# A change to a kernel

A Trainium2 kernel in raw Bass. Each change is traced through the code before it is run; then its result is given, and at the end why.

## The inputs

From the reference program:

~~~python
D_MODEL = 1024
BATCH = 1
SEQ = 128
DEPTH = 2
DEC_BATCH = 1
DEC_SEQ = 512
PAST_LEN = 128
GRID_W = 64
HY_W = 256
HY_ORDER = 2
N_BANDS = 8
POS_EMB = 1 + 2 * N_BANDS
FILT_HID = 64
N_HEADS = 8
Q_LORA = 256
KV_LORA = 128
NOPE_DIM = 64
ROPE_DIM = 32
V_DIM = 64
ROPE_BASE = 10000.0
Q_BLOCK = 128
FN_GROUPS = 4
FN_GROUP_W = 64
FN_W = FN_GROUPS * FN_GROUP_W
N_BRANCH = 3
D_FF = 2816
EPS = 1e-6
IN_COLS = 3 * HY_W + Q_LORA + KV_LORA + ROPE_DIM + FN_W + N_BRANCH * D_MODEL
kernel_name = 'hybrid_hyena_mla_fnet_diffusion_step'
_drawn_inputs = setup_inputs
def setup_inputs(seed: int = 0) -> dict:
    key = jax.random.key(seed)
    ks = jax.random.split(key, 32)
    f32 = jnp.float32
    def nrm(k, shape, scale=1.0):
        return jax.random.normal(k, shape, f32) * scale
    D = D_MODEL
    return {
        'x_prompt': nrm(ks[0], (BATCH, SEQ, D)),
        'x_sample': nrm(ks[1], (DEC_BATCH, DEC_SEQ, D)),
        'cache_ckv': nrm(ks[2], (DEC_BATCH, DEPTH, PAST_LEN, KV_LORA)),
        'cache_krope': nrm(ks[3], (DEC_BATCH, DEPTH, PAST_LEN, ROPE_DIM)),
        'c': nrm(ks[4], (DEC_BATCH, D)),
        'c_ctx': nrm(ks[5], (D,)),
        'w_ada': nrm(ks[6], (DEPTH, D, 9 * D), 0.5 * D ** -0.5),
        'b_ada': nrm(ks[7], (DEPTH, 9 * D), 0.01),
        'norm_g': 1.0 + nrm(ks[8], (DEPTH, 3, D), 0.05),
        'w_ffn_up': nrm(ks[9], (DEPTH, 2, D, 2 * D_FF), D ** -0.5),
        'w_ffn_down': nrm(ks[10], (DEPTH, 2, D_FF, D), D_FF ** -0.5),
        'w_in': nrm(ks[11], (DEPTH, D, IN_COLS), D ** -0.5),
        'hy_conv_w': nrm(ks[12], (DEPTH, 3, 3 * HY_W), 3 ** -0.5),
        'hy_conv_b': nrm(ks[13], (DEPTH, 3 * HY_W), 0.01),
        'hy_filt_w1': nrm(ks[14], (DEPTH, POS_EMB, FILT_HID), POS_EMB ** -0.5),
        'hy_filt_b1': nrm(ks[15], (DEPTH, FILT_HID), 0.1),
        'hy_filt_w2': nrm(ks[16], (DEPTH, FILT_HID, FILT_HID), FILT_HID ** -0.5),
        'hy_filt_b2': nrm(ks[17], (DEPTH, FILT_HID), 0.1),
        'hy_filt_w3': nrm(ks[18], (DEPTH, FILT_HID, 2 * HY_ORDER * HY_W), FILT_HID ** -0.5),
        'hy_skip': nrm(ks[19], (DEPTH, HY_ORDER, HY_W), 0.5),
        'w_hy_out': nrm(ks[20], (DEPTH, HY_W, D), HY_W ** -0.5),
        'q_norm_g': 1.0 + nrm(ks[21], (DEPTH, Q_LORA), 0.05),
        'w_qb': nrm(ks[22], (DEPTH, Q_LORA, N_HEADS * (NOPE_DIM + ROPE_DIM)), Q_LORA ** -0.5),
        'kv_norm_g': 1.0 + nrm(ks[23], (DEPTH, KV_LORA), 0.05),
        'w_kvb': nrm(ks[24], (DEPTH, KV_LORA, N_HEADS * (NOPE_DIM + V_DIM)), KV_LORA ** -0.5),
        'w_mla_o': nrm(ks[25], (DEPTH, N_HEADS * V_DIM, D), (N_HEADS * V_DIM) ** -0.5),
        'w_fnet': nrm(ks[26], (DEPTH, FN_W, D), FN_W ** -0.5),
        'w_out': nrm(ks[27], (DEPTH, D, D), D ** -0.5),
        'final_g': 1.0 + nrm(ks[28], (D,), 0.05),
    }
def setup_inputs(seed=0):
    import zlib
    import numpy as np
    out = dict(_drawn_inputs(seed))
    spreads = {}
    factors = {'cache_ckv': 8.0,
     'cache_krope': 8.0,
     'b_ada': 3.813,
     'hy_conv_b': 23.735,
     'hy_filt_b1': 6.957,
     'hy_filt_b2': 5.897,
     'q_norm_g': 8.0}
    for name, (base, spread) in spreads.items():
        noise = np.random.default_rng([zlib.crc32(name.encode()), seed]).standard_normal(out[name].shape)
        drawn = base * np.exp(spread * noise) if base else spread * noise
        out[name] = __import__('jax').numpy.asarray(drawn.astype(out[name].dtype))
    for name, factor in factors.items():
        out[name] = (out[name] * factor).astype(out[name].dtype)
    return out
~~~

## The kernel

This version passes the check below. Parts that the changes do not touch are left out, as marked.

~~~python
import math
from contextlib import ExitStack
from itertools import accumulate
import numpy as np
import concourse.bass as bass
import concourse.mybir as mybir
F32 = mybir.dt.float32
F32R = mybir.dt.float32r
ALU = mybir.AluOpType
ACT = mybir.ActivationFunctionType
AX = mybir.AxisListType
P = 128
D = 1024
KT = D // P
TL, TC = 512, 128
T = TL + TC
TH = T // 2
DEPTH = 2
PAST = 128
HYW = 256
NB = 8
FHID = 64
HEADS = 8
NOPE, ROPE, VD = 64, 32, 64
QK = NOPE + ROPE
KEYS = T + PAST
# ... lines 27 to 34 left out
for _n, _w in [("conv", 24), ("skip", 4), ("q_g", 2), ("kv_g", 1), ("b1", 1), ("b2", 1),
               ("w1", FHID), ("w2", 2 * FHID), ("ckv", PAST), ("w3", 4 * HYW)]:
# ... lines 37 to 40 left out
ADA_TILES = 72
CST = {}
_at = 0
for _n, _w in [("decay", 5 * HYW), ("rope", TL), ("ident", P), ("ones", P), ("eps", 1), ("final_g", KT),
# ... lines 45 to 49 left out
HALVES = [[(0, TH, 0)], [(TH, TL, 0), (TL, T, 1)]]
TOKEN_COLS = [(0, 0), (P, 0), (TH - P, TH - 2 * P)]
SEGMENTS = [(0, 0, TH, 0, TH, 0), (1, 0, TL - TH, TH, TL, 0), (1, TL - TH, TH, TL, T, 1)]
GROUPS = [(0, 0, TL), (1, TL, T)]
# ... lines 54 to 59 stand in the diff
PREPARED = {5: 0, 8: 1, 11: 2, 14: 3, 17: 4, 20: 5}
CATCH_UP = [p + 1 for p in PREPARED]
def with_tables(kinds, gap):
    return [each for i, kind in enumerate(kinds) for each in [kind] + [gap] * (i in PREPARED)]
KINDS = with_tables(LAYER_KINDS, "prepare") + LAYER_KINDS
LAYER_AT = [0, len(KINDS) - len(LAYER_KINDS)]
TABLE_OF = {KINDS.index("kept", LAYER_AT[l]) + i: t for l in range(DEPTH) for i, t in enumerate(TABLE_ORDER)}
PREPARE_OF = dict(zip([p for p, kind in enumerate(KINDS) if kind == "prepare"], PREPARED.values()))
# ... lines 68 to 74 stand in the diff
            [0, 0, 2, 2, 1, 1, 1, 1] + [0] * 4 + [1] * 8 + [0] * 4 + [1] * 6 + [1, 1, 0, 0]]
ADA_LAYER = ADA_PLAN[0] + [0] * (len(LAYER_KINDS) - 2 * len(FFN_KINDS)) + ADA_PLAN[1]
# ... lines 77 to 86 left out
def head_order():
    order = []
    for n in range(5 * HEADS + 2):
# ... lines 90 to 96 stand in the diff
        if n >= 2:
            order += [("T", n - 2)] + [("F", 0)] * (n != 2)
            if n % 5 == 1:
                order += [("P", (n - 2) // 5)] + [("F", 0)] * (n not in (6, 11, 16, 21))
        if n % 10 == 1 and n < 5 * HEADS:
            order.append(("V", n // 10))
    order += [("F", 0)] * 2
    done, first, fills, out, busy = {}, {}, 0, [], []
    for at, (what, n) in enumerate(order):
        if what == "F":
# ... lines 107 to 110 left out
        elif what == "Q" and n % 2 == 0:
# ... lines 112 to 114 left out
        elif what == "P":
            busy.append((order.index(("T", 5 * n + 3)), at))
    rounds, splits, last = {}, {}, 0
    for panel in range(2, 18):
# ... lines 119 to 124 left out
        split = last + 2
        for a, b in busy:
            if a <= split < b:
                split = b
# ... lines 129 to 131 left out
    for at, (what, n) in enumerate(order):
# ... lines 133 to 157 left out
    def __call__(self, sem, k=1):
# ... lines 159 to 162 left out
def program(nc, x, w_ada, w_up, w_down, w_mix, w_qkv, w_gate, w_proj, w_out, tables, small, cst_in, cvec, feats, par,
            w_first, c_cols, y_out, ckv_out, krope_out):
    ctx = ExitStack()
    with ctx:
        def sem(name):
            return ctx.enter_context(nc.semaphore(name))
# ... lines 169 to 176 left out
        (h, raw, whi), at = place(base, ("h", [P, KT, T], F32), ("raw", [P, SLOTS, PANEL], F32), ("whi", [P, SLOTS, PANEL], F32R))
        (wlo,), _ = place(base + 4 * KT * T, ("wlo", [P, SLOTS, PANEL], F32R))
        SM0 = at
        (smh, sml, cs_t, pr, ada, gm), at = place(
            at, ("small_hi", [P, NSM], F32R), ("small_lo", [P, NSM], F32R), ("constants", [P, NCST], F32),
            ("params", [P, NPAR], F32), ("ada_t", [P, DEPTH * ADA_TILES, 2], F32), ("norm_scale", [P, 24, 2], F32))
        (stat, rs, rr, lrs, lrr, inv), at = place(
            at, ("softmax_stats", [P, 16], F32), ("rms", [P, 8], F32), ("inv_rms", [P, 8], F32),
            ("low_rms", [P, 16], F32), ("low_inv_rms", [P, 16], F32), ("inv_l1", [P, 8], F32))
# ... lines 186 to 188 left out
        (xh, xl), at = place(X0, ("x_hi", [P, 8, T], F32R), ("x_lo", [P, 8, T], F32R))
        N0 = at
        (nh, nl), at = place(N0, ("n_hi", [P, KT, T], F32R), ("n_lo", [P, KT, T], F32R))
# ... lines 192 to 207 left out
        (qa, kvr, krr), A0 = place(W0, ("q_low", [P, 2, T], F32), ("kv_low", [P, T], F32), ("k_rope_h2", [P, T], F32))
# ... lines 209 to 231 left out
        (uh, ul, art), _ = place(base, ("u_hi", [P, 5, HYW], F32R), ("u_lo", [P, 5, HYW], F32R), ("att_scaled", [P, 3, T], F32))
# ... lines 233 to 236 left out
        (krt0,), _ = place(XL, ("k_rope_tmp", [P, TL], F32))
        (pth, ptl), _ = place(base, ("probs_t_hi", [P, 5, TL], F32R), ("probs_t_lo", [P, 5, TL], F32R))
        (vh, vl, krt), _ = place(SM0, ("v_hi", [P, KEYS], F32R), ("v_lo", [P, KEYS], F32R), ("q_rope_tmp", [P, TL], F32))
        (kh, kl, kh1, kl1, pm, qf, ckh, ckl), end4 = place(
            A0, ("k_hi", [P, KEYS], F32R), ("k_lo", [P, KEYS], F32R), ("k_hi1", [P, KEYS], F32R), ("k_lo1", [P, KEYS], F32R),
            ("probs", [P, 2, T], F32), ("q_f32", [P, T], F32), ("ckv_hi", [P, KEYS], F32R), ("ckv_lo", [P, KEYS], F32R))
        (qh,), _ = place(X0 + 6 * XT, ("q_hi", [P, 2, T], F32R))
        (ql,), _ = place(XL + 6 * XT, ("q_lo", [P, 2, T], F32R))
        gate_out, _ = place(CS0, ("gate_out0", [P, T], F32), ("gate_out1", [P, T], F32))
        (pch, pcl), _ = place(PR0 + 4000, ("ctx_probs_hi", [P, TC], F32R), ("ctx_probs_lo", [P, TC], F32R))
        khs, kls = (kh, kh1), (kl, kl1)
        assert max(end1, end2, end3, end4) <= nc.sbuf_usable_end
        (gb, yc, prod), _ = place(W0, ("gates", [P, 3, 3, T], F32), ("mixed", [P, 2, T], F32), ("branch", [P, T], F32))
        tps = ctx.enter_context(nc.psum_tensor("tile_psum", [P, 2, 2, 512], F32))
        mps = ctx.enter_context(nc.psum_tensor("misc_psum", [P, 2, 2, 512], F32))
        def flat(ps, s):
            return ps[:, s].rearrange("p a b -> p (a b)")
        def halves(ap):
            return ap.rearrange("p (a b) -> p a b", a=2)
# ... lines 256 to 260 left out
        kro = prm("w3", 0, T)
        ident, ones, eps = cst("ident"), cst("ones"), cst("eps")
        scaled = [tn[:, b // 2, b % 2 * TH:(b % 2 + 1) * TH] for b in range(4)]
        sq_half = [sq[:, b * TH:(b + 1) * TH] for b in range(2)]
        ccs = lrs
# ... lines 266 to 271 stand in the diff
        hi_ready, lo_ready = sem("panel_hi_ready"), sem("panel_lo_ready")
        early_in, piece_in = [sem(f"ada_early_in{k}") for k in range(4)], [sem(f"ada_rows_in{k}") for k in range(2)]
# ... lines 274 to 301 left out
        start_tables, fq_kept, fq_in = sem("start_tables_in"), [sem(f"freq_kept{b}") for b in range(4)], [sem(f"freq_in{o}") for o in range(2)]
        freq_ready, spec_hi, spec_ready = sem("y_freq_ready"), sem("spectrum_hi"), sem("spectrum_ready")
# ... lines 304 to 309 stand in the diff
        credit = {q_split.name: 1}
        c_keep = nc.dram_tensor("c_keep", [P, 2, D], F32).ap()
# ... lines 312 to 334 left out
            def misc(self):
                s, self.miscs = self.miscs % 2, self.miscs + 1
                return Slot(s, misc_done[s], misc_free[s], self.due)
        block = ctx.enter_context(nc.Block())
        @block.tensor
        def _(pe):
# ... lines 341 to 362 left out
            def blk(p, b, n=P):
                s = p % SLOTS
                return whi[:, s, b * P:b * P + n], wlo[:, s, b * P:b * P + n]
            def mm3(outs, w, xs, first, last):
                for n, (a, b) in enumerate(((0, 0), (0, 1), (1, 0))):
                    for o, x_ in zip(outs, xs):
                        ins = pe.matmul(o, w[a], x_[b], start=first and n == 0, stop=last and n == 2)
                return ins
            def tile():
                return taken(slots.tile()).s
            def taken(slot):
                pe.wait_ge(slot.free, slot.reusable_at)
                return slot
            def misc_slot():
                return taken(slots.misc())
            def misc():
                return misc_slot().s
# ... lines 380 to 564 left out
            for l in range(DEPTH):
# ... lines 566 to 718 left out
                pe.wait_ge(low_split, due(low_split, 4))
# ... lines 720 to 723 left out
                keys, vals, turned = [None] * HEADS, None, None
                def part_of_gate(f):
# ... lines 726 to 731 left out
                    for k in range(0, 6) if f % 2 == 0 else range(6, KT):
                        if f == 0 or f == 1:
                            pe.wait_ge(back[2 * k // KT], back_at[2 * k // KT])
                        for b, x_ in enumerate((nh, nl)):
                            pe.matmul(out, blk(p, b0 + k)[0], x_[:, k, tok], start=k == 0 and b == 0, stop=False)
                    if f % 2:
                        panel_lo(p)
                        for k in range(KT):
                            ins = pe.matmul(out, blk(p, b0 + k)[1], nh[:, k, tok], start=False, stop=k == KT - 1)
                        ins.then_inc(fill_done, 1)
                        freed[p] = (fill_done, job0 + q + 1)
                for what, n in HEAD_ORDER:
                    h_, qt = n // 5, n % 5
                    s = panel0 + n // 2 * 4
                    if what == "Q":
# ... lines 747 to 749 left out
                        t = taken(slots.head_tile())
                        for k in range(2):
                            ins = mm3([tps[:, t.s, j, 0:TH] for j in range(2)], blk(s, 2 * (n % 2) + k),
# ... lines 753 to 761 stand in the diff
                        vals = m = taken(slots.misc())
# ... lines 763 to 783 stand in the diff
                        pe.wait_ge(prob_ready, due(prob_ready))
                        for kt in range(5 if qt < 4 else 1):
                            ins = pe.transpose(flat(tps, t.s)[:, kt * P:(kt + 1) * P], probs(n)[:, kt * P:(kt + 1) * P], ident)
                        ins.then_inc(t.done, 1)
                    elif what == "P":
                        for t in (turned, vals):
# ... lines 790 to 799 stand in the diff
                all_read(tile_free)
                pe.wait_ge(fill_free, 48 * (l + 1))
# ... lines 802 to 896 left out
        def _(pool):
# ... lines 898 to 902 left out
            for p, kind in enumerate(KINDS):
# ... lines 904 to 909 left out
                if p in PROJ_AT:
# ... lines 911 to 914 left out
                    for c in range(3 * KT):
                        if c == 3 * KT - 4:
                            pool.wait_ge(q_split, 1 + HEADS * (l + 1))
                            gates_kept(0)
                            pool.dma_start(gb[:, 0], g_keep[0]).then_inc(g_in[0], 16)
                        if c == 3 * KT - 1:
                            pool.wait_ge(prob_in, 5 * HEADS * (l + 1))
                            for hl, x_ in enumerate((xh, xl)):
                                pool.dma_start(x_[:, 6:8, :].bitcast(F32), x_keep[hl]).then_inc(x_back, 16)
# ... lines 924 to 938 left out
        def _(act):
# ... lines 940 to 942 left out
            def round_panel():
                p = at[0]
                at[0] += 1
                if p < len(KINDS) and KINDS[p] != "kept":
                    r, cols = p % SLOTS, WIDTH.get(KINDS[p], PANEL)
                    act.wait_ge(loaded[r], 16 * (p // SLOTS + 1))
                    act.activation(whi[:, r, 0:cols], raw[:, r, 0:cols], ACT.Copy).then_inc(hi_ready, 1)
# ... lines 950 to 960 left out
            def misc():
                return seen(slots.misc())
# ... lines 963 to 968 left out
            def root(out, width, m, ready):
                act.activation(halves(out), mps[:, m.s, :, 0:TH], ACT.Sqrt, bias=eps, scale=1.0 / width).then_inc(ready, 1)
            hi_made = [0]
            def token_root(j):
# ... lines 973 to 975 left out
                act.activation(rs[:, 3 * j:3 * j + 3], mps[:, m, 0, 0:6:2], ACT.Sqrt, bias=eps, scale=1.0 / D).then_inc(rms_out, 1)
            def norm_hi(layer, i, j, ks):
                for k in ks:
# ... lines 979 to 981 left out
                    for a, b, g in HALVES[j]:
                        ins = act.activation(nh[:, k, a:b], src[:, a - j * TH:b - j * TH], ACT.Identity,
                                             bias=ada[:, layer * ADA_TILES + 24 * i + k, g:g + 1])
# ... lines 985 to 1018 left out
            def ffn(norm, last):
                for c, n in enumerate(CHUNKS):
                    for i, j in walk(n, first=c == 0):
# ... lines 1022 to 1025 left out
                        act.activation(xh[:, i, tok], hf[:, i % 2, tok], ACT.Copy).then_inc(hid_hi, 1)
# ... lines 1027 to 1037 left out
            def split_hi(out, src, ready=op_hi):
                act.activation(out, src, ACT.Copy).then_inc(ready, 1)
            def sin(n, hidden, inner, z):
                slots.misc()
                act.wait_ge(sin_in, due(sin_in))
                F = slice(0, P if n else FHID)
                act.activation((hidden if n else inner)[F, :], z[F, :], ACT.Sin).then_inc(sin_out, 1)
# ... lines 1045 to 1054 left out
            def first_filter(o, f):
                m = tile()
                if f < 4:
                    if o:
                        act.wait_ge(fq_kept[f], 32)
                    act.activation(fqp[:, f, 1, :], tps[:, m.s, 1, :], ACT.Copy).then_inc(odd_out, 1)
                    first_slots[o, f] = m
                    return
                act.activation(fqo[:, o, :], tps[:, m.s, 0, :], ACT.Copy).then_inc(m.free, 1)
# ... lines 1064 to 1104 left out
            act.activation(ada_rows[:, :], tps[0:2, t.s, 0, :], ACT.Copy).then_inc(t.free, 1)
# ... lines 1106 to 1115 left out
            for l in range(DEPTH):
# ... lines 1117 to 1184 left out
                act.activation(halves(kvr[:, :]), tile2(t), ACT.Copy).then_inc(t.free, 1)
# ... lines 1186 to 1192 left out
                act.activation(halves(krr[FHID:P, :]), tps[FHID:P, t.s, :, 0:TH], ACT.Copy).then_inc(t.free, 1)
# ... lines 1194 to 1197 left out
                act.dma_start(krope_out[l], krr[FHID:FHID + ROPE, TL:T]).then_inc(krope_stored, 16)
# ... lines 1199 to 1202 left out
                def filter_(o, f):
                    m = tile()
                    if f == 4:
                        act.activation(fqs[o][:, f, :], tps[:, m.s, 0, :], ACT.Copy).then_inc(m.free, 1)
                    else:
                        act.activation(fqs[o][:, f + 2, :], tps[:, m.s, 1, :], ACT.Copy).then_inc(odd_out, 1)
# ... lines 1209 to 1218 left out
                def forward(o, f):
# ... lines 1220 to 1222 left out
                    if (o, f) == (1, 2):
                        act.wait_ge(fn_lo[0].free, fn_lo[0].free_at)
                        for hl, x_ in enumerate((xh, xl)):
                            act.dma_start(x_keep[hl], x_[:, 6:8, :].bitcast(F32)).then_inc(x_kept, 16)
# ... lines 1227 to 1229 left out
                def low_sums():
                    m = tile()
                    act.activation(lrs[:, 0:5], tps[:, m.s, 0, 0:10:2], ACT.Sqrt, bias=eps, scale=1.0 / (2 * P))
                    act.activation(lrs[:, 5:10], tps[:, m.s, 0, 10:20:2], ACT.Sqrt, bias=eps, scale=1.0 / P).then_inc(m.free, 1)
# ... lines 1234 to 1243 left out
                def tokens(step):
# ... lines 1245 to 1247 left out
                    for c in range(2):
                        t = tile()
                        split_hi(xh[:, 6 + c, :], flat(tps, t.s)[:, 0:T])
# ... lines 1251 to 1253 left out
                R = slice(NOPE, QK)
                def rotary_keys(k_):
                    split_hi(k_[R, 0:T], kro[R, :], low_hi)
                    split_hi(k_[R, T:KEYS], prm("krope")[R, :], low_hi)
                def inverse(o):
                    if o == 0:
                        act.wait_ge(spec_ready, 10 * l + 5)
                        act.dma_start(nl[:, 0:4, :].bitcast(F32), n_keep[1][:, 0:4]).then_inc(back[0], 16)
                        slots.tile()
                        tile()
# ... lines 1264 to 1270 stand in the diff
                    rotary_keys(kh)
                    slots.tile()
# ... lines 1273 to 1279 left out
                    steps[what](*which)
                def keep_z():
# ... lines 1282 to 1288 stand in the diff
                    act.wait_ge(fill_done, 48 * l + q + 1)
                    if l or q >= 4:
                        act.wait_ge(g_kept[q // 2 % 2], 16 * (12 * l + q // 4))
                    act.activation(gate_out[q // 2 % 2][:, q % 2 * TH:(q % 2 + 1) * TH], tps[:, 1, q % 2, 0:TH], ACT.Copy).then_inc(fill_free, 1)
                for what, n in HEAD_ORDER:
                    h_, qt = n // 5, n % 5
# ... lines 1295 to 1320 stand in the diff
                        if qt < 4:
                            split_hi(pth[:, :, qt * P:(qt + 1) * P], flat(tps, t.s)[:, 0:T].rearrange("p (a t) -> p a t", a=5))
                        else:
                            split_hi(pch[:, :], tps[:, t.s, 0, 0:TC])
                    elif what == "P":
                        t = seen(slots.head_tile())
                        rows = slice((n % 2) * VD, (n % 2 + 1) * VD)
                        split_hi(xh[rows, 2 + n // 2, :], flat(tps, t.s)[rows, 0:T])
                    elif what == "F" and n >= 2 and n % 2 == 0:
# ... lines 1330 to 1351 left out
        def _(dve):
# ... lines 1353 to 1369 left out
            def own(ins):
                ins.then_inc(dve_own, 1)
                dve.wait_ge(dve_own, due(dve_own))
# ... lines 1373 to 1377 left out
            def misc():
                return seen(slots.misc())
            def tile2(t):
                return tps[:, t.s, :, 0:TH]
            def lo_part(out, src, hi, ready, after=None):
                after = op_hi if after is None else after
                dve.wait_ge(after, due(after))
                dve.tensor_tensor(out, src, hi.bitcast(F32), ALU.subtract).then_inc(ready, 1)
            def add_square():
                dve.wait_ge(sq_out, due(sq_out))
                dve.tensor_tensor(acc[:, :], acc[:, :], sq[:, :], ALU.add).then_inc(sq_used, 1)
# ... lines 1389 to 1424 left out
            def finish(j, m):
                seen(m)
                fg = cst("final_g")
                for k in range(KT):
                    hs = h[:, k, j * TH:(j + 1) * TH]
                    dve.scalar_tensor_tensor(out=hs, in0=hs, scalar=fg[:, k:k + 1], in1=mps[:, m.s, 1, 0:TH],
                                             op0=ALU.mult, op1=ALU.mult).then_inc(y_ready, 1)
# ... lines 1432 to 1481 left out
            def update(section, i, j):
                t = tile()
                for m in range(2):
                    for a, b, g in HALVES[j]:
                        hs = h[:, 2 * i + m, a:b]
# ... lines 1487 to 1530 left out
            def ffn(f, norm, m1, last):
                plan = ADA_PLAN[f]
                for c, n in enumerate(CHUNKS):
                    for i, j in walk(n, first=c == 0):
# ... lines 1535 to 1537 left out
                        dve.tensor_tensor(hf[:, i % 2, tok], sg[:, i % 2, tok], tps[:, t.s, 1, 0:TH], ALU.mult).then_inc(t.free, 1)
# ... lines 1539 to 1557 left out
            R, R2 = slice(NOPE, QK), slice(QK, P)
            rope = cst("rope")
            def mlp(n, z, k_, r):
                m, bias = misc(), prm(("b1", "b2")[n])
                magic, c1 = 1.5 * 2 ** 23, 6.28125
                F = slice(0, P if n else FHID)
                dve.tensor_scalar(halves(z[F, :]), mps[F, m.s, :, 0:TH], bias[F, :], None, ALU.add).then_inc(m.free, 1)
# ... lines 1565 to 1570 left out
                dve.tensor_scalar(r[F, :], r[F, :], 3.1415925, -3.1415925, ALU.min, ALU.max).then_inc(sin_in, 1)
# ... lines 1572 to 1581 left out
            def made_taps(out, t, m):
                dve.tensor_tensor(out.rearrange("p (a c) -> p a c", a=2), mps[:, m.s, 0, :].rearrange("p (a c) -> p a c", a=2),
                                  decay[:, t * HYW:(t + 1) * HYW].unsqueeze(1).broadcast_to([P, 2, HYW]), ALU.mult).then_inc(taps_ready, 1)
                dve.wait_ge(taps_ready, due(taps_ready))
                dve.sem_inc(m.free, 1)
            def small_lo():
                dve.wait_ge(small_hi, due(small_hi))
                dve.tensor_tensor(sml[:, :], smraw[:, :], smh[:, :].bitcast(F32), ALU.subtract).then_inc(small_split, 1)
# ... lines 1590 to 1600 left out
            def norms(o):
                m = misc()
                iv = inv[:, 4 * o:4 * o + 4]
                dve.tensor_scalar(iv, mps[:, m.s, 0, 0:8:2], EPS, None, ALU.add).then_inc(m.free, 1)
# ... lines 1605 to 1619 left out
            def first_turned():
                m = misc()
                dve.tensor_copy(ada[:, ADA_DOTS:ADA_EARLY, :].rearrange("p t g -> p (t g)"), mps[:, m.s, 0, 0:8]).then_inc(m.free, 1)
# ... lines 1623 to 1627 left out
            def both_halves(m, low, high):
                dve.wait_ge(odd_out, due(odd_out))
                own(dve.tensor_tensor(low, tps[:, m.s, 0, :], high, ALU.add))
                dve.tensor_tensor(high, tps[:, m.s, 0, :], high, ALU.subtract).then_inc(m.free, 1)
# ... lines 1632 to 1651 left out
            for l in range(DEPTH):
# ... lines 1653 to 1743 left out
                def forward(o, f):
# ... lines 1745 to 1753 left out
                    dve.tensor_tensor(p2[:, :, :], u, im, ALU.mult).then_inc(m.free, 1)
                    dve.wait_ge(m.free, m.free_at)
                    dve.tensor_tensor(yf[:, f % 2, 0:HYW], p1[:, 0, :], p2[:, 1, :], ALU.subtract)
                    dve.tensor_tensor(yf[:, f % 2, HYW:], p2[:, 0, :], p1[:, 1, :], ALU.add).then_inc(freq_ready, 1)
# ... lines 1758 to 1763 left out
                def rotary_keys(k_h, k_l):
                    for a, b, src in ((0, T, kro[R, :]), (T, KEYS, prm("krope")[R, :])):
                        ins = dve.tensor_tensor(k_l[R, a:b], src, k_h[R, a:b].bitcast(F32), ALU.subtract)
                    own(ins)
                def queries():
                    dve.wait_ge(krope_stored, due(krope_stored, 16))
                    for k in range(2):
                        dve.wait_ge(low_hi, due(low_hi))
                        dve.tensor_tensor(qnl[:, k, :], art[:, k, :], qnh[:, k, :].bitcast(F32), ALU.subtract).then_inc(low_split, 1)
                def inverse(o):
                    tiles = []
                    for c in range(2):
                        v = hyx[:, 4 + c, :]
                        ins = dve.tensor_scalar(v, v, prm("skip", 2 * o + c, 2 * o + c + 1), None, ALU.mult)
# ... lines 1778 to 1784 stand in the diff
                        t = tile()
                        tiles.append(t)
                        v = hyx[:, 4 + c, :]
                        for g, a, b in GROUPS:
                            ins = dve.scalar_tensor_tensor(out=v[:, a:b], in0=flat(tps, t.s)[:, a:b],
                                                           scalar=inv[:, 4 * o + 2 * c + g:4 * o + 2 * c + g + 1],
                                                           in1=v[:, a:b], op0=ALU.mult, op1=ALU.add)
                        ins.then_inc(t.free, 1)
                    for c, t in enumerate(tiles):
                        v = hyx[:, 4 + c, :]
                        dve.wait_ge(t.free, t.free_at)
                        dve.tensor_tensor(v, v, hyx[:, 2 * o + c, :], ALU.mult).then_inc(v_ready if o == 0 else z_new, 1)
# ... lines 1797 to 1805 left out
                def low_spread():
                    for rows, k0, g in (((kvr[:, :],), 2, "kv_g"), ((qa[:, 0, :], qa[:, 1, :]), 0, "q_g")):
                        m = misc()
                        for i, src in enumerate(rows):
                            dve.scalar_tensor_tensor(out=art[:, k0 + i, :], in0=src, scalar=prm(g, i, i + 1),
                                                     in1=flat(mps, m.s)[:, 0:T], op0=ALU.mult, op1=ALU.mult).then_inc(low_ready, 1)
# ... lines 1812 to 1821 stand in the diff
                    for t in range(5):
                        taps(0, t)
# ... lines 1824 to 1828 left out
                    steps[what](*which)
                dve.wait_ge(z_new, due.now(z_new) + 2)
# ... lines 1831 to 1841 stand in the diff
                for what, n in HEAD_ORDER:
# ... lines 1843 to 1874 stand in the diff
                        m = scored[n]
                        w = TL + PAST if qt < 4 else TC
                        dve.wait_ge(m.free, m.free_at)
                        own(dve.reciprocal(stat[:, c:c + 1], stat[:, 6 + c:7 + c]))
                        p = probs(n)[:, 0:w]
                        dve.tensor_scalar(p, p, stat[:, c:c + 1], None, ALU.mult).then_inc(prob_ready, 1)
                    elif what == "T":
                        t = seen(slots.head_tile())
                        if qt < 4:
                            out, hi = [x_[:, :, qt * P:(qt + 1) * P] for x_ in (ptl, pth)]
                            lo_part(out, flat(tps, t.s)[:, 0:T].rearrange("p (a t) -> p a t", a=5), hi, t.free)
                        else:
                            lo_part(pcl[:, :], tps[:, t.s, 0, 0:TC], pch[:, :], t.free)
                    elif what == "P":
                        t = seen(slots.head_tile())
                        rows = slice((n % 2) * VD, (n % 2 + 1) * VD)
                        lo_part(xl[rows, 2 + n // 2, :], flat(tps, t.s)[rows, 0:T], xh[rows, 2 + n // 2, :], t.free)
                dve.sem_inc(heads_done, 1)
                for m in range(KT):
                    dve.wait_ge(gate_on, due(gate_on))
                    y = yc[:, m % 2, :]
                    for at_b, (b, _, _) in enumerate(PROJECTIONS):
# ... lines 1897 to 1904 left out
                    dve.tensor_tensor(y, y, prod[:, :], ALU.add).then_inc(y_done, 1)
# ... lines 1906 to 1913 left out
def transform_tables():
    def odd(n, at, scale=1.0):
# ... lines 1916 to 1930 left out
    gc, gs = whole(TC, (TC * 64) ** -0.5)
    small = np.concatenate([cc, cs, cc.T / TC, cs.T / TC] + bd + [gc, -gs], axis=1)
    return tables.astype(np.float32), small.astype(np.float32)
def filter_features(n):
# ... lines 1935 to 1939 left out
    f = np.concatenate([tn[:, None], np.cos(a), -np.sin(a)], axis=1)
    deltas = np.linspace(math.log(1e-2) / 1.5, math.log(1e-2) / 0.3, HYW, dtype=np.float32)
    return f.astype(np.float32), np.exp(-tn[:, None] * np.abs(deltas)[None, :]).astype(np.float32)
def constants():
    cst = np.zeros((P, NCST), np.float32)
    def put(name, a):
        cst[:a.shape[0], CST[name][0]:CST[name][0] + a.shape[1]] = a
    (f1, d1), (f2, d2) = filter_features(TL), filter_features(TC)
    put("decay", np.concatenate([d1[own] for own in OF_TILE[:4]] + [d2], axis=1))
    n_freq = ROPE // 4
    inv = (10000.0 ** (-np.arange(n_freq, dtype=np.float32) / n_freq)).astype(np.float32)
    tok = np.arange(TL)
    ang = [(tok // GRID_W)[:, None] * inv[None], (tok % GRID_W)[:, None] * inv[None]]
# ... lines 1953 to 1959 stand in the diff
    put("eps", np.full((P, 1), EPS, np.float32))
    feats = np.zeros((P, T), np.float32)
    feats[:17, :TL], feats[:17, TL:] = np.concatenate([f1[own] for own in OF_TILE[:4]]).T, f2.T
# ... lines 1963 to 1966 left out
def as_panel(bs):
    return np.concatenate(bs, axis=1)
def feature_major(a):
    return np.ascontiguousarray(a.T.reshape(-1, P, a.shape[0]).transpose(1, 0, 2))
def lay_out(inp):
    f = np.float32
    swap = np.concatenate([np.arange(8, 16), np.arange(8), np.arange(24, 32), np.arange(16, 24)])
# ... lines 1974 to 1977 left out
    down, at = [], 0
# ... lines 1979 to 1982 left out
    w_down8 = np.stack(down[:2], axis=2).reshape(DEPTH * 2 * 8, P, PANEL)
    w_down6 = down[2].reshape(DEPTH * 2 * 4, P, 2 * 6 * P)
    w_mix, w_qkv, w_gate, w_proj, w_out, par = [], [], [], [], [], []
    for l in range(DEPTH):
        w = inp["w_in"][l]
        zero = np.zeros((D, NOPE), f)
        kr = w[:, 1152:1184]
        cols = [w[:, 1184:1440], w[:, 0:256], w[:, 768:1024], w[:, 256:768], w[:, 1024:1152], np.concatenate([zero, kr, kr[:, swap]], axis=1)]
        b = blocks(np.concatenate(cols, axis=1))
        w_mix += [as_panel([b[k, m] for m in (2 * i, 2 * i + 1) for k in range(KT)]) for i in range(6)]
# ... lines 1993 to 2000 stand in the diff
        ys = [blocks(inp[n][l]) for n in ("w_hy_out", "w_mla_o", "w_fnet")]
        tiles = [(m, b_) for m in range(KT) for b_ in range(3)]
# ... lines 2003 to 2008 left out
        p = np.zeros((P, NPAR), f)
        def put(name, a, row=0):
            p[row:row + a.shape[0], PAR[name][0]:PAR[name][0] + a.shape[1]] = a
        cw = np.concatenate([inp["hy_conv_w"][l], inp["hy_conv_b"][l][None]], axis=0)
# ... lines 2013 to 2021 left out
        put("krope", inp["cache_krope"][0, l].T, NOPE)
# ... lines 2023 to 2055 left out
~~~

## The check

Each version is built for the chip and then run in the instruction-level simulator with its race detector on. The run must end, and the outputs must be finite and agree with the reference within bounds. A version can fail by a data race, a semaphore race, a deadlock, NaN or inf, wrong values, a read of memory that it has not written, or a refusal by the build. The simulator fills memory that was never written with NaN and refuses most reads of bytes that still belong to an earlier tile. The race detector takes semaphore waits and drains, with what follows from them, as order. Queue order serves between TensorE's matmuls and transposes, except in the row-tile case below; on another engine it does not order a compute instruction's write after an earlier compute instruction's read, whatever the distance. It also counts as data races, when nothing orders them, two engines on one PSUM bank and 32-partition quadrant, reads included; two matmuls from different row tiles of one tiling mode into one bank and quadrant; and two Pool instructions in which different Q7 cores both read or both write the same 16 partitions, the cores being counted from each operand's start partition. A wait on an engine's compute instruction covers its earlier compute instructions. Most reads of SBUF or PSUM bytes last written under another tensor's name are refused, padding included.

## Change 1, to the kernel above

~~~diff
--- before.py
+++ after.py
@@ -54,6 +54,10 @@
 OF_TILE = [slice(2 * t * P + odd, 2 * (t + 1) * P, 2) for odd in range(2) for t in range(2)] + [slice(TL, T)]
 SLOTS = 3
 AHEAD = 2
+ROWS = [slice(0, QK), slice(0, P)]
+NOPE_AT = [slice(0, NOPE), slice(P - NOPE, P)]
+ROPE_AT = [slice(NOPE, QK), slice(0, ROPE)]
+TURN_AT = [slice(QK, P), slice(ROPE, 2 * ROPE)]
 FFN_KINDS = [kind for c in CHUNKS for kind in ["up"] * c + [f"down{c}"] * 4]
 TABLE_ORDER = (0, 1, 2, 3, 4, 5, 0, 1, 2, 3)
 LAYER_KINDS = FFN_KINDS + ["mix"] * 6 + ["kept"] * 10 + (["heads"] + ["gate"] * 3) * 4 + ["proj"] * 4 + ["out"] * 4 + FFN_KINDS
@@ -68,7 +72,7 @@
 PROJ_AT = [KINDS.index("proj", LAYER_AT[l]) for l in range(DEPTH)]
 ROUNDED = list(accumulate(kind != "kept" for kind in KINDS))
 LOW_ARRIVED = [16 * sum(KINDS[q] == "kept" for q in range(p % SLOTS, p + 1, SLOTS)) for p in range(len(KINDS))]
-WIDTH = {"heads": 7 * P, "down6": 12 * P}
+WIDTH = {"heads": 6 * P, "down6": 12 * P}
 ADA_EARLY = 16
 ADA_DOTS = 12
 ADA_PLAN = [[0, 0, 2, 2, 1, 1, 1, 1] + [1] * 4 + [2] * 8 + [2, 2, 1, 1] + [2] * 6 + [1, 1, 0, 0],
@@ -90,7 +94,7 @@
         if n < 5 * HEADS:
             if n % 10 == 0:
                 for hd in (n // 5, n // 5 + 1):
-                    order += [("Q", hd), ("F", 0)] + [("F", 0)] * (n == 0) + [("K", hd), ("QS", hd)] + [("F", 0)] * (hd == 0)
+                    order += [("Q", hd), ("F", 0)] + [("F", 0)] * (n == 0) + [("K", hd)] * (hd % 2 == 0) + [("QS", hd)] + [("F", 0)] * (hd == 0)
             order += [("S", n), ("F", 0)]
         if 1 <= n <= 5 * HEADS:
             order.append(("N", n - 1))
@@ -266,6 +270,10 @@
         junk = tn[:, :, :].rearrange("p a t -> p (a t)")[:, 0:D]
         def probs(n):
             return prm("w3", 0, T) if n % 3 == 2 else pm[:, n % 3, :]
+        def scores(s, qt):
+            return mps[:, s, :, 0:TH] if qt < 4 else mps[:, s, 0, 0:TC]
+        def keys_of(p, qt):
+            return halves(p) if qt < 4 else p[:, 0:TC]
         def smat(ap, at, n=P):
             return ap[:, at:at + n]
         loaded, low_loaded = [sem(f"panel_loaded{s}") for s in range(SLOTS)], [sem(f"panel_low_loaded{s}") for s in range(SLOTS)]
@@ -304,6 +312,7 @@
         u_split, op_hi, z_new, z_split, y_done = sem("u_split"), sem("operand_hi"), sem("z_new"), sem("z_split"), sem("y_done")
         low_inv = sem("low_inv_rms")
         asq_ready, low_ready, low_hi, low_split = sem("low_squares"), sem("low_scaled"), sem("low_hi"), sem("low_split")
+        key_split, keys_cleared, keys_turned = sem("key_split"), sem("keys_cleared"), sem("keys_turned")
         krope_ready, q_copy, q_roped, q_split = sem("k_roped_ready"), sem("q_copied"), sem("q_roped_ready"), sem("q_split")
         prob_in, prob_ready = sem("neg_max_ready"), sem("probs_ready")
         y_ready, stored = sem("y_ready"), sem("outputs_stored")
@@ -753,9 +762,9 @@
                                       xs_of(qnh, qnl, k), k == 0, k == 1)
                         ins.then_inc(t.done, 1)
                     elif what == "K":
-                        keys[n] = m = taken(slots.misc())
+                        keys[n] = keys[n + 1] = m = taken(slots.misc())
                         ks = [slice(0, KEYS // 2), slice(KEYS // 2, KEYS)]
-                        mm3([mps[:, m.s, j, 0:KEYS // 2] for j in range(2)], blk(s, 4 + n % 2),
+                        mm3([mps[:, m.s, j, 0:KEYS // 2] for j in range(2)], blk(s, 4),
                             [(ckh[:, j], ckl[:, j]) for j in ks], True, True).then_inc(m.done, 1)
                     elif what == "V":
                         s = panel0 + 4 * n
@@ -763,21 +772,23 @@
                         for kt in range(6):
                             kk = slice(kt * P, (kt + 1) * P)
                             ins = mm3([mps[:, m.s, kt // 3, (kt % 3) * P:(kt % 3 + 1) * P]], (ckh[:, kk], ckl[:, kk]),
-                                      [blk(s, 6)], True, True)
+                                      [blk(s, 5)], True, True)
                         ins.then_inc(m.done, 1)
                         freed[s] = (m.done, m.done_at)
                     elif what == "S":
                         if qt == 0:
+                            if h_ % 2:
+                                pe.wait_ge(keys_turned, l + 1)
                             pe.wait_ge(keys[h_].free, keys[h_].free_at)
                             pe.wait_ge(q_split, due(q_split))
                         m = misc()
-                        kh_, kl_ = khs[h_ % 2], kls[h_ % 2]
-                        w = (qh[0:QK, h_ % 2, qt * P:(qt + 1) * P], ql[0:QK, h_ % 2, qt * P:(qt + 1) * P])
+                        kh_, kl_ = [x_[ROWS[h_ % 2], :] for x_ in (khs[h_ % 2], kls[h_ % 2])]
+                        w = [x_[ROWS[h_ % 2], h_ % 2, qt * P:(qt + 1) * P] for x_ in (qh, ql)]
                         if qt < 4:
-                            mm3([mps[:, m, 0, :]], w, [(kh_[0:QK, 0:TL], kl_[0:QK, 0:TL])], True, True)
-                            ins = mm3([mps[:, m, 1, 0:P]], w, [(kh_[0:QK, T:KEYS], kl_[0:QK, T:KEYS])], True, True)
+                            own = [slice(TC + j * TH, TC + (j + 1) * TH) for j in range(2)]
+                            ins = mm3([mps[:, m, j, 0:TH] for j in range(2)], w, [(kh_[:, kk], kl_[:, kk]) for kk in own], True, True)
                         else:
-                            ins = mm3([mps[:, m, 0, 0:P]], w, [(kh_[0:QK, TL:T], kl_[0:QK, TL:T])], True, True)
+                            ins = mm3([mps[:, m, 0, 0:P]], w, [(kh_[:, 0:TC], kl_[:, 0:TC])], True, True)
                         ins.then_inc(misc_done[m], 1)
                     elif what == "T":
                         turned = t = taken(slots.head_tile())
@@ -790,10 +801,9 @@
                             pe.wait_ge(t.free, t.free_at)
                         t = taken(slots.head_tile())
                         for kt in range(5):
-                            vt = kt if kt < 4 else 5
-                            kk = slice(vt * P, (vt + 1) * P)
+                            kk = slice((kt + 1) * P, (kt + 2) * P)
                             mm3([tps[:, t.s, 0, :]], (vh[:, kk], vl[:, kk]), [(pth[:, kt, :], ptl[:, kt, :])], kt == 0, kt == 4)
-                        mm3([tps[:, t.s, 1, 0:TC]], (vh[:, TL:T], vl[:, TL:T]), [(pch[:, :], pcl[:, :])], True, True)\
+                        mm3([tps[:, t.s, 1, 0:TC]], (vh[:, 0:TC], vl[:, 0:TC]), [(pch[:, :], pcl[:, :])], True, True)\
                             .then_inc(t.done, 1)
                     elif what == "F":
                         part_of_gate(n)
@@ -1264,7 +1274,8 @@
                         return
                     act.dma_start(nl[:, 4:KT, :].bitcast(F32), n_keep[1][:, 4:KT]).then_inc(back[1], 16)
                     act.wait_ge(spec_ready, 10 * (l + 1))
-                    split_hi(ckh[:, 0:T], art[:, 2, :], low_hi)
+                    act.activation(ckh[:, 0:TC], art[:, 2, TL:T], ACT.Copy)
+                    split_hi(ckh[:, TC:T], art[:, 2, 0:TL], low_hi)
                     split_hi(ckh[:, T:KEYS], prm("ckv"), low_hi)
                     act.dma_start(ckv_out[l], art[:, 2, TL:T]).then_inc(stored, 16)
                     act.wait_ge(krope_ready, due(krope_ready))
@@ -1282,7 +1293,9 @@
                     for c in range(2):
                         act.wait_ge(z_new, due(z_new))
                         split_hi(xh[:, c, :], hyx[:, 4 + c, :])
-                    rotary_keys(kh1)
+                    act.wait_ge(keys_cleared, l + 1)
+                    act.activation(kh1[ROPE_AT[1], :], kh[ROPE_AT[0], :].bitcast(F32), ACT.Copy)
+                    act.activation(kl1[ROPE_AT[1], :], kl[ROPE_AT[0], :].bitcast(F32), ACT.Copy).then_inc(keys_turned, 1)
                 act.wait_ge(stored, due(stored, 16))
                 act.wait_ge(x_kept, due(x_kept, 32))
                 def gate_job(q):
@@ -1295,26 +1308,28 @@
                     if what == "Q":
                         t = seen(slots.head_tile())
                         act.wait_ge(q_split, due(q_split))
-                        act.activation(halves(qf[0:NOPE, :]), tps[0:NOPE, t.s, :, 0:TH], ACT.Copy)
-                        act.activation(qf[R, TL:T], tps[R, t.s, 1, TL - TH:TH], ACT.Copy).then_inc(q_copy, 1)
+                        N, Q = NOPE_AT[n % 2], ROPE_AT[n % 2]
+                        act.activation(halves(qf[N, :]), tps[N, t.s, :, 0:TH], ACT.Copy)
+                        act.activation(qf[Q, TL:T], tps[Q, t.s, 1, TL - TH:TH], ACT.Copy).then_inc(q_copy, 1)
                     elif what == "K":
+                        if n == 0:
+                            keep_z()
                         m = misc()
-                        split_hi(halves(khs[n % 2][0:NOPE, :]), mps[0:NOPE, m.s, :, 0:KEYS // 2])
+                        for k_, N in zip(khs, NOPE_AT):
+                            split_hi(halves(k_[N, :]), mps[N, m.s, :, 0:KEYS // 2])
                     elif what == "R":
                         round_panel()
                     elif what == "QS":
                         act.wait_ge(q_roped, due(q_roped))
-                        split_hi(qh[0:QK, n % 2, :], qf[0:QK, :])
-                        if n == 0:
-                            keep_z()
+                        split_hi(qh[ROWS[n % 2], n % 2, :], qf[ROWS[n % 2], :])
                     elif what == "V":
                         m = misc()
                         split_hi(halves(vh[:, :]), mps[:, m.s, :, 0:KEYS // 2])
                     elif what == "S":
                         m = misc()
-                        w, c = (TL + PAST if qt < 4 else TC), n % 3
+                        c = n % 3
                         act.wait_ge(prob_in, due(prob_in))
-                        act.activation(probs(n)[:, 0:w], flat(mps, m.s)[:, 0:w], ACT.Exp, bias=stat[:, 3 + c:4 + c],
+                        act.activation(keys_of(probs(n), qt), scores(m.s, qt), ACT.Exp, bias=stat[:, 3 + c:4 + c],
                                        scale=QK ** -0.5, accum_out=stat[:, 6 + c:7 + c]).then_inc(m.free, 1)
                     elif what == "T":
                         t = seen(slots.head_tile())
@@ -1778,7 +1793,8 @@
                     own(ins)
                     if o == 1:
                         dve.wait_ge(low_hi, due(low_hi, 4))
-                        dve.tensor_tensor(ckl[:, 0:T], art[:, 2, :], ckh[:, 0:T].bitcast(F32), ALU.subtract).then_inc(low_split, 1)
+                        dve.tensor_tensor(ckl[:, 0:TC], art[:, 2, TL:T], ckh[:, 0:TC].bitcast(F32), ALU.subtract)
+                        dve.tensor_tensor(ckl[:, TC:T], art[:, 2, 0:TL], ckh[:, TC:T].bitcast(F32), ALU.subtract).then_inc(low_split, 1)
                         dve.tensor_tensor(ckl[:, T:KEYS], prm("ckv"), ckh[:, T:KEYS].bitcast(F32), ALU.subtract).then_inc(low_split, 1)
                         split_panel()
                     for c in range(2):
@@ -1812,10 +1828,10 @@
                             dve.wait_ge(low_ready, due(low_ready))
                         dve.sem_inc(m.free, 1)
                         if k0 == 2:
-                            dve.tensor_copy(kro[R, TL:T], krr[R, TL:T])
+                            dve.tensor_copy(kro[R, 0:TC], krr[R, TL:T])
                             dve.tensor_tensor(krt0[R, :], krr[R2, 0:TL], rope[R2, :], ALU.mult)
-                            own(dve.tensor_tensor(kro[R, 0:TL], krr[R, 0:TL], rope[R, :], ALU.mult))
-                            dve.tensor_tensor(kro[R, 0:TL], kro[R, 0:TL], krt0[R, :], ALU.add).then_inc(krope_ready, 1)
+                            own(dve.tensor_tensor(kro[R, TC:T], krr[R, 0:TL], rope[R, :], ALU.mult))
+                            dve.tensor_tensor(kro[R, TC:T], kro[R, TC:T], krt0[R, :], ALU.add).then_inc(krope_ready, 1)
                             dve.wait_ge(krope_ready, due(krope_ready))
                 if l:
                     dve.wait_ge(decay_in, due(decay_in, 16))
@@ -1831,11 +1847,12 @@
                 rotary_keys(kh, kl)
                 split_panel()
                 def keep_z():
+                    for k_ in (kh1, kl1):
+                        ins = dve.memset(k_[ROPE:P - NOPE, :].bitcast(F32), 0.0)
+                    ins.then_inc(keys_cleared, 1)
                     for c in range(2):
                         lo_part(xl[:, c, :], hyx[:, 4 + c, :], xh[:, c, :], z_split)
-                    dve.wait_ge(low_hi, due(low_hi, 2))
                     dve.wait_ge(z_split, due(z_split, 2))
-                    rotary_keys(kh1, kl1)
                 due(z_new, 2)
                 due(low_split, 4)
                 scored = {}
@@ -1843,32 +1860,32 @@
                     h_, qt, c = n // 5, n % 5, n % 3
                     if what == "Q":
                         t = seen(slots.head_tile())
+                        Q, Q2 = ROPE_AT[n % 2], TURN_AT[n % 2]
                         dve.wait_ge(q_copy, due(q_copy))
                         for bank, c0, c1, t0, t1, g in SEGMENTS[:2]:
-                            dve.tensor_tensor(krt[R, t0:t1], tps[R2, t.s, bank, c0:c1], rope[R2, t0:t1], ALU.mult)
+                            dve.tensor_tensor(krt[Q, t0:t1], tps[Q2, t.s, bank, c0:c1], rope[Q2, t0:t1], ALU.mult)
                         for bank, c0, c1, t0, t1, g in SEGMENTS[:2]:
-                            ins = dve.tensor_tensor(qf[R, t0:t1], tps[R, t.s, bank, c0:c1], rope[R, t0:t1], ALU.mult)
+                            ins = dve.tensor_tensor(qf[Q, t0:t1], tps[Q, t.s, bank, c0:c1], rope[Q, t0:t1], ALU.mult)
                         ins.then_inc(t.free, 1)
                         dve.wait_ge(t.free, t.free_at)
-                        dve.tensor_tensor(qf[R, 0:TL], qf[R, 0:TL], krt[R, :], ALU.add).then_inc(q_roped, 1)
+                        dve.tensor_tensor(qf[Q, 0:TL], qf[Q, 0:TL], krt[Q, :], ALU.add).then_inc(q_roped, 1)
                         dve.wait_ge(q_roped, due(q_roped))
                     elif what == "K":
+                        if n == 0:
+                            keep_z()
                         m = misc()
-                        lo_part(halves(kls[n % 2][0:NOPE, :]), mps[0:NOPE, m.s, :, 0:KEYS // 2],
-                                halves(khs[n % 2][0:NOPE, :]), m.free)
+                        for k_h, k_l, N, split in zip(khs, kls, NOPE_AT, (key_split, m.free)):
+                            lo_part(halves(k_l[N, :]), mps[N, m.s, :, 0:KEYS // 2], halves(k_h[N, :]), split)
                     elif what == "L":
                         split_panel()
                     elif what == "QS":
-                        lo_part(ql[0:QK, n % 2, :], qf[0:QK, :], qh[0:QK, n % 2, :], q_split)
-                        if n == 0:
-                            keep_z()
+                        lo_part(ql[ROWS[n % 2], n % 2, :], qf[ROWS[n % 2], :], qh[ROWS[n % 2], n % 2, :], q_split)
                     elif what == "V":
                         m = misc()
                         lo_part(halves(vl[:, :]), mps[:, m.s, :, 0:KEYS // 2], halves(vh[:, :]), m.free)
                     elif what == "S":
                         scored[n] = m = misc()
-                        w = TL + PAST if qt < 4 else TC
-                        own(dve.tensor_reduce(stat[:, c:c + 1], flat(mps, m.s)[:, 0:w], AX.X, ALU.max))
+                        own(dve.tensor_reduce(stat[:, c:c + 1], scores(m.s, qt), AX.XY if qt < 4 else AX.X, ALU.max))
                         dve.tensor_scalar(stat[:, 3 + c:4 + c], stat[:, c:c + 1], -QK ** -0.5, None, ALU.mult)\
                             .then_inc(prob_in, 1)
                     elif what == "N":
@@ -1953,7 +1970,8 @@
     cos = np.concatenate([np.cos(a) for a in ang for _ in range(2)], axis=1)
     sin = np.concatenate([sg * np.sin(a) for a in ang for sg in (-1, 1)], axis=1)
     rope = np.zeros((P, TL), np.float32)
-    rope[NOPE:QK], rope[QK:] = cos.T, sin.T
+    for c_at, s_at in zip(ROPE_AT, TURN_AT):
+        rope[c_at], rope[s_at] = cos.T, sin.T
     put("rope", rope)
     put("ident", np.eye(P, dtype=np.float32))
     put("ones", np.ones((P, P), np.float32))
@@ -1993,8 +2011,9 @@
         qb, kvb = inp["w_qb"][l].reshape(2, P, HEADS, QK), inp["w_kvb"][l].reshape(P, HEADS, NOPE + VD)
         for i in range(4):
             hs = (2 * i, 2 * i + 1)
-            bs = [np.concatenate([qb[k, :, hh], qb[k, :, hh, NOPE:][:, swap]], axis=1) for hh in hs for k in range(2)]
-            bs += [np.concatenate([kvb[:, hh, :NOPE], np.zeros((P, P - NOPE), f)], axis=1) for hh in hs]
+            qs = [[qb[k, :, hh, :NOPE], qb[k, :, hh, NOPE:], qb[k, :, hh, NOPE:][:, swap]] for hh in hs for k in range(2)]
+            bs = [np.concatenate(parts if at < 2 else parts[1:] + parts[:1], axis=1) for at, parts in enumerate(qs)]
+            bs += [np.concatenate([kvb[:, hh, :NOPE] for hh in hs], axis=1)]
             bs += [np.concatenate([kvb[:, hh, NOPE:] for hh in hs], axis=1)]
             w_qkv.append(as_panel(bs))
         g = blocks(w[:, 1440:])
~~~

### Trace

1. The diff, hunk by hunk.
 - `ROWS`, `NOPE_AT`, `ROPE_AT`, `TURN_AT`: partition ranges per head parity.
 - `WIDTH["heads"]`: 7 to 6 blocks.
 - Head order: `("K", hd)` only for even heads.
 - `scores`, `keys_of`: views of `mps` and the probabilities.
 - New semaphores `key_split`, `keys_cleared`, `keys_turned`.
 - PE: one K product per pair from block 4, V from block 5, S over `ROWS`, keys reordered, P value tiles shifted.
 - ACT: `ckh` copy split in two, `keep_z` copies rope keys into `kh1`/`kl1`, Q/K/QS/S rows.
 - DVE: `ckl`, `kro` reordered, memset in `keep_z`, Q/K/QS/S rows, max over `AX.XY`.
 - Host: rope table twice, `w_qkv` packing.

2. Packing. `qs` runs over (head, k), so `at < 2` is the even head with [nope, rope, swapped]; the odd head gets [rope, swapped, nope]. An odd Q tile then has rope at rows 0:32, turned at 32:64, nope at 64:128, matching `ROPE_AT[1]`, `TURN_AT[1]`, `NOPE_AT[1]`. Blocks 0 to 3 are Q (`2 * (n % 2) + k`), block 4 holds both heads' nope keys as columns 0:64 and 64:128, and block 5 the values. Six blocks agree with `6 * P`. The table puts cos at 64:96 and 0:32, sin at 96:128 and 32:64. The DRAM load that uses `WIDTH` is among the left-out lines.

3. Key order. `ckh` columns are context 0:128, latent 128:640, past 640:768. `kro` has context at 0:TC and latent at TC:T, with `krope` at T:KEYS, so nope and rope agree. S uses slices 128:448 and 448:768, 320 each, into two banks. `mm3` starts each bank at n == 0 only. `halves(p)` puts them at 0:320 and 320:640, giving latent 512 then past 128. P takes value tiles (kt+1) = 1..5, which are the four latent tiles and the past tile. Context queries use 0:128 in keys and values. All orders match.

4. Are the odd head's 128 contracted rows all written? `kh1` rows 0:32 come from `act.activation(kh1[ROPE_AT[1], :], kh[ROPE_AT[0], :]...)`, rows 32:64 from `dve.memset(k_[ROPE:P - NOPE, :]...)`, rows 64:128 from K; `kl1` likewise. On the query side, `qh[ROWS[1], 1, :]` copies `qf[0:128]`. Rows 32:64 of `qf` are not written by an odd Q; they hold the preceding even head's nope values from `qf[0:64]`. They are finite, written under that name, and meet zero keys. Their contribution is 0.

5. Does the turned copy read completed data? `kh[64:96]` is written by ACT with two `low_hi` increments. DVE waits `due(low_hi, 4)` in `inverse(1)`: the ckh pieces still give two increments and `rotary_keys(kh)` two. DVE then writes `kl[64:96]`, with `own(ins)`, before `keep_z`; the memset increments `keys_cleared`, and ACT waits for `l + 1`. That one wait covers both sources, including ACT's own earlier write. The removed `rotary_keys(kh1)` gave two `low_hi`, and the removed `due(low_hi, 2)` consumed two, so layer 1 stays aligned. `low_split` also stays at four: two from `queries`, two from ckl (the first ckl part has no increment, but the next instruction's covers it).

6. Does PE see the rope rows? S with qt 0 of an odd head waits `keys_turned >= l + 1`, from the last of the two ACT copies. In layer 0, h_ = 1 waits 1, and heads 3, 5, 7 find it already true; K of later pairs rewrites only rows 64:128 of `kh1`. In layer 1 the value 2 comes after a new memset and copy. The even head needs neither.

7. K counts and banks. ACT makes two `split_hi`, so `op_hi` rises twice; DVE's two `lo_part` calls wait one step each and raise `key_split`, then `m.free`. The slot is released once, by the later DVE instruction. `key_split` has no waiter. While DVE reads `mps` rows 0:64, ACT may read 64:128 of the same bank. The Trainium skill's PSUM page states that different quadrants of one bank may be accessed together, and these are quadrants 0–1 against 2–3. The second DVE read waits for the second ACT copy. No collision.

8. Overwriting `kh1` earlier than before: at n = 10, K2 now rewrites `kh1[64:128]`, last read by S9. PE issues S9 ahead of K2, and ACT's `misc()` waits K2's done. Matmuls complete in program order by the skill's TensorE page, so S9 has finished; DVE follows through `op_hi`. Closed for every later pair.

9. `keep_z` moved before K0. ACT order of `op_hi`: z, z, K, K, QS; DVE's `lo_part` order: z, z, K, K, QS. Could a cycle arise? DVE issues the memset before waiting on ACT; ACT raises both z copies before waiting `keys_cleared`. Neither blocks. By then both engines have seen Q0's tile, so PE's earlier reads of xh and of whatever shares the bytes of `kh1` are complete. DVE has waited `q_copy`, which covers ACT's earlier reads. `kro` is reused as `probs(2)` only later, after its last reader.

10. Reuse of `qf`: Q1 on ACT waits `q_split`, raised by DVE's `lo_part`, which itself waited `op_hi` from QS0. Both readers of head 0 are past. DVE writes `qf[0:32]` after `q_copy`; QS1 waits `q_roped`. `krt[0:32]` is new rows of the same allocation; each head's last read is closed by the `q_roped` wait.

11. Legality. Memset starts at partition 32 with 32 rows; the ACT copies read from 64 and write at 0, both 32-row quadrants. The F32R zeros go through a bitcast, and the turned values are already rounded. DVE's two-SBUF-input operations use one row range each. Max with `AX.XY` over [128, 2, 320] yields one value per partition, and Exp with `accum_out` sums the 640 results along the free dimensions, as the skill's activation page describes for the accumulator. Local `own` in the PE branch meets no printed PE use of another `own`.

12. Removing odd K steps from the order drops a misc turn on PE, ACT and DVE alike, since all walk `HEAD_ORDER`. The fills are untouched. The placement arithmetic is partly left out, so its result is not judged.

13. Weighing: no printed line gives a fault. The riskiest new access is ACT's read of `kl[64:96]` and PE's read of the assembled `kh1`; `act.wait_ge(keys_cleared, l + 1)` and `pe.wait_ge(keys_turned, l + 1)` close them. The forecast is a pass, with residual doubt over the builder's view of the XY reduction and the hidden scheduling lines.

Verdict before the run: it passes the check (chance of passing: 84 in 100).

### Result

The version failed with a data race.

~~~text
RaceCondition: Single-core race (core 0)
WRITE(k_lo1_137) without proper synchronization with prior op READ(hyena_x_97) which is Activation instruction #333, but this WRITE is only synchronized with Activation instructions through #332.
Prior Instruction I-24015 : ACT Activation wait:S[z_new]>=1 out=[dt.float32r@x_hi_65_set:[[5120, 128], [1, 640]]] in=[dt.float32@hyena_x_97_set+2560:[[3840, 128], [1, 640]], 0, 1, 0] func=ActivationFunctionType.Copy  update:S[operand_hi]++1
Current Instruction I-27726 : DVE Memset out=[dt.float32@k_lo1_137_set+24576:[[768, 32], [1, 768]]] mode=Const constant=0  update:S[keys_cleared]++1
~~~

## Trying a fix

The write is DVE's memset of `kl1` in `keep_z`: offset 24576 is 32 * 768, so rows 32:64. The earlier read is ACT instruction #333, the layer-0 copy of `hyx[:, 4, :]` (2560 = 4 * 640) into `xh`; DVE is synchronized only through #332. The race shows that `kl1` shares bytes with that z data. The change put the memset before `lo_part`, whose wait on `op_hi` covers ACT's read. `lo_part` also reads z, so z could be zeroed before either split; step 9 accepted this order after checking only for a cycle. A repair must place both clears after both engines' z reads. The existing `z_split` wait supplies that; an ACT wait alone would leave DVE's reads open. ACT's turned copies and K writes then follow through `keys_cleared`.

~~~diff
--- before.py
+++ after.py
@@ -1848,10 +1848,10 @@
                 split_panel()
                 def keep_z():
+                    for c in range(2):
+                        lo_part(xl[:, c, :], hyx[:, 4 + c, :], xh[:, c, :], z_split)
+                    dve.wait_ge(z_split, due(z_split, 2))
                     for k_ in (kh1, kl1):
                         ins = dve.memset(k_[ROPE:P - NOPE, :].bitcast(F32), 0.0)
                     ins.then_inc(keys_cleared, 1)
-                    for c in range(2):
-                        lo_part(xl[:, c, :], hyx[:, 4 + c, :], xh[:, c, :], z_split)
-                    dve.wait_ge(z_split, due(z_split, 2))
                 due(z_new, 2)
                 due(low_split, 4)
~~~

Each `lo_part` waits for its ACT copy, and the `z_split` wait finishes DVE's reads, so both memsets follow every printed read of z in `keep_z`. ACT raises both `op_hi` steps before it waits for `keys_cleared`, so no cycle arises and no count changes. ACT's writes to `kh1` and `kl1` inherit the order. Remaining risk is a later fault that this one hid, such as another reader of the shared bytes or the left-out scheduling; a pass is likely. Chance of passing: 83 in 100.

The patched version passed the check.

The pass confirms that both memsets after the `z_split` wait end the reported race; the patched version was not run on a chip. It cures the fault with waits already there and gives up the clearing of rows 32:64 while z is still being split. The cause says that step 9 accepted the order "after checking only for a cycle"; that step also checked earlier PE and ACT reads. The cause also says that a repair must place both clears after both engines' z reads; the message shows this for `kl1` alone, and the version before the change passed with ACT writing `kh1` rows 64:96 without a printed wait for DVE's reads of z.

## Why change 1 failed

The rule comes from the check and the message: a write may not start before another engine's earlier read of the same bytes is known complete, and, except on TensorE, queue order does not order a compute instruction's write after the same engine's earlier compute instruction's read. Before the change, DVE wrote `kl1` rows 64:96 after its `z_split` wait, and rows 0:64 later, at K1. A chip is exposed too: the Trainium skill's overview says engines synchronise only through semaphores. Even if ACT won, DVE's later subtraction would read zeros in the shared bytes.

The trace in hindsight. Step 9 went wrong. It covers the reads before `keep_z`: its `q_copy` wait belongs to Q0, ahead of the z copies. It never asked whether the readers inside `keep_z` itself share bytes with `kh1` or `kl1`.

The placement of `hyx` is left out, but the old order points to it: `keep_z` on DVE did `lo_part` twice, then `dve.wait_ge(low_hi, due(low_hi, 2))` and `dve.wait_ge(z_split, due(z_split, 2))`, and only then `rotary_keys(kh1, kl1)`. A DVE wait on DVE's own `z_split` before writing `kl1` suggests that those writes overlay what was just read. On ACT, `rotary_keys(kh1)` followed both copies with no printed wait between, so that order gives no such hint about `kh1`. Step 5 counted the removed `low_hi` wait; no step asked what the `z_split` wait protected, though the new writes to `kh1` and `kl1` now stood above it. Step 13 repeats the miss: it calls two reads of the new rows the riskiest accesses and weighs no write, neither the memset of `kl1` nor ACT's turned copy into `kl1`, which `keys_cleared` released without regard to DVE's reads of z.

To carry over. When a change moves a write ahead of a wait that used to precede it, ask what that wait protected, and treat every read between the two places as a possible reader of the same bytes when buffers are placed over one another.
